# A change to a kernel

A Trainium2 kernel in raw Bass. Each change is traced through the code before it is run; then its result is given, and at the end why.

## The inputs

From the reference program:

~~~python
D_MODEL = 1024
BATCH = 1
SEQ = 1024
DEPTH = 1
DEC_BATCH = 8
DEC_SEQ = 16
PAST_LEN = 512
CHUNK = 64
QUERY_BLOCK = CHUNK
N_HEADS = 8
HEAD_DIM = 64
ATT_WIDTH = N_HEADS * HEAD_DIM
N_IDX_HEADS = 8
IDX_DIM = 64
MAX_TOPK = 256
D_RNN = D_MODEL
N_RNN_BLOCKS = 8
RNN_BLOCK = D_RNN // N_RNN_BLOCKS
CONV_WIDTH = 4
LRU_C = 8.0
N_GROUPS = 4
EXPERTS_PER_GROUP = 4
N_EXPERTS = N_GROUPS * EXPERTS_PER_GROUP
TOP_K_EXPERTS = 2
D_EXPERT = 256
ROPE_THETA = 10000.0
LN_EPS = 1e-5
DN_ALPHA = (2.0 * DEPTH) ** 0.25
DN_BETA = (8.0 * DEPTH) ** -0.25
SPLITS = (ATT_WIDTH, ATT_WIDTH, ATT_WIDTH, N_IDX_HEADS * IDX_DIM, IDX_DIM, N_IDX_HEADS,
          D_RNN, D_RNN, D_MODEL, D_MODEL)
D_IN_PROJ = int(sum(SPLITS))
SPLIT_POINTS = tuple(int(v) for v in np.cumsum(SPLITS)[:-1])
kernel_name = 'hybrid_dsa_rglru_hmoe_stream'
~~~

The reference program's inputs, by name, type and shape:

~~~text
x_prompt: float32 [1, 1024, 1024]
x_sample: float32 [8, 16, 1024]
cache_k: float32 [1, 8, 512, 8, 64]
cache_v: float32 [1, 8, 512, 8, 64]
cache_k_idx: float32 [1, 8, 512, 64]
state_conv: float32 [1, 8, 3, 1024]
state_h: float32 [1, 8, 1024]
w_in: float32 [1, 1024, 6216]
conv_w: float32 [1, 4, 1024]
conv_b: float32 [1, 1024]
w_rg_a: float32 [1, 8, 128, 128]
b_rg_a: float32 [1, 1024]
w_rg_x: float32 [1, 8, 128, 128]
b_rg_x: float32 [1, 1024]
lru_lambda: float32 [1, 1024]
w_branch_attn: float32 [1, 512, 1024]
w_branch_rnn: float32 [1, 1024, 1024]
w_out: float32 [1, 1024, 1024]
ln1_g: float32 [1, 1024]
ln1_b: float32 [1, 1024]
w_router_group: float32 [1, 1024, 4]
b_router_group: float32 [1, 4]
w_router_expert: float32 [1, 1024, 16]
b_router_expert: float32 [1, 16]
w_gate_up: float32 [1, 16, 1024, 512]
w_down: float32 [1, 16, 256, 1024]
ln2_g: float32 [1, 1024]
ln2_b: float32 [1, 1024]
~~~

## The kernel

This version passes the check below. Parts that the changes do not touch are left out, as marked.

~~~python
import numpy as np
import concourse.bass as bass
from concourse import mybir
D = 1024
KB = D // 128
PROMPT, BATCH_S, SEQ_S, PAST = 1024, 8, 16, 512
TP = PROMPT // 128
TOK = PROMPT + BATCH_S * SEQ_S
TT = TOK // 128
H, HD = 8, 64
CHUNK = 64
LS = PAST + SEQ_S
LK = PAST + 128
NSEL_P, NSEL_S = 256, LS // 4
RB, RC = 3, TOK // 3
E, DE = 16, 256
MS = 192
MR = MS // 2
MT_MAX = TOK // MS
ALPHA = 2.0 ** 0.25
# ... lines 21 to 24 left out
CHUNKS = [("qi", 1536, 256), ("qi", 1792, 256), ("kw", 2048, 72), ("q", 0, 256), ("q", 256, 256),
# ... lines 26 to 34 left out
    cs = np.concatenate([cos, cos, -sin, sin], axis=1).reshape(TT, 128, 4 * half)
# ... lines 36 to 45 left out
def build(nc, I, O):
    f32, f32r, bf16, i32 = mybir.dt.float32, mybir.dt.float32r, mybir.dt.bfloat16, mybir.dt.int32
    ALU, ACT, AX = mybir.AluOpType, mybir.ActivationFunctionType, mybir.AxisListType
    def sb(name, shape, at, dt=f32):
        return nc.alloc_sbuf_tensor_at(name, shape, dt, offset=at)
    sem_names = {}
    def sem(name):
        sem_names[name] = nc.alloc_semaphore(name)
        return sem_names[name]
    def wait(eng, s, v):
        if not isinstance(v, int) or v > 0:
            eng.wait_ge(s, v)
# ... lines 58 to 67 left out
    MISC = small("misc", [128, 128 + 128 + 8 + 20 + 1])
# ... lines 69 to 71 left out
    VEC = small("channel_vectors", [128, KB, NV])
    HB = small("half_gate_biases", [128, KB, 2])
# ... lines 74 to 81 left out
    NMX = small("minus_row_max", [128, 8 * H + BATCH_S])
    SUMS = small("row_sum", [128, 8 * H + BATCH_S])
# ... lines 84 to 86 left out
    IDENT = MISC[:, 0:128]
    SAMEQ = MISC[:, 128:256]
    OFB = MISC[:, 256:264]
    PRIO = MISC[:, 264:284]
    XHo = A1
    XLo = XHo + 36864
    R2 = XLo + 36864
# ... lines 94 to 97 left out
    END = 229344
# ... lines 99 to 112 left out
    SC = sb("scores", [128, o + LK], R5)
# ... lines 114 to 166 left out
    OUTC = sb("conv_and_h_out", [128, KB, 36], A1 - 1152)
    OUTR = sb("conv_and_h_rows", [36, D], R2 + 4608)
    XC = sb("conv_out", [128, TOK], R2)
    TA = sb("gate_a", [128, TOK], R2 + 4608)
    AA = sb("decay", [128, TOK], R2 + 9216)
    HH = sb("hidden", [128, TOK], R2 + 13824)
    RNH0 = sb("rnn_hi_0", [128, 4, TOK], R2, f32r)
    RNH1 = sb("rnn_hi_1", [128, 4, TOK], W0, f32r)
# ... lines 175 to 181 stand in the diff
    C0 = M2 + 16384
    RLG = sb("router", [128, KB, 20], C0)
# ... lines 184 to 186 left out
    G1 = sb("g1", [128, 12, TT], C0 + 6848)
    BEFORE = sb("earlier_tokens", [128, 128], A0)
    ONES = sb("ones", [128, 128], A0 + 512)
    ST = sb("ln_stats", [128, TT, 54], A0 + 1024)
    SLOTF = sb("slot_f32", [128, 2, TT], A0 + 2976)
    SLOT = sb("slot", [128, 2, TT], A0 + 3072, i32)
    EOFF = sb("expert_offset", [128, 2, E], A0 + 3168)
    NMAXF = sb("largest_expert_f32", [128, 1], A0 + 3296)
    NMAX = sb("largest_expert", [128, 1], A0 + 3328, i32)
    M3 = C0 + 9216
# ... lines 197 to 202 stand in the diff
    HE = sb("expert_hidden", [128, 2, 2, MS], R2 + 47104)
    SE = sb("expert_silu", [128, 2, 2, MS], R2 + 50176)
    assert R2 + 50176 + 3072 <= M2
# ... lines 206 to 211 left out
    WG_D = I["w_gate_up"].rearrange("e (k p) n -> e p k n", p=128)
    WD_D = I["w_down"].rearrange("e (k p) n -> e p k n", p=128)
    PS = nc.alloc_psum_tensor("psum", [128, 8, 512], f32)
    s_ablk = sem("ablk")
# ... lines 216 to 219 left out
    s_co = sem("co")
# ... lines 221 to 235 left out
    s_gate = sem("gate")
# ... lines 237 to 243 left out
    s_lnp = sem("lnp")
    s_max = sem("max")
    s_mhi = sem("mhi")
    s_st = sem("states_stored")
# ... lines 248 to 255 stand in the diff
    s_ot = sem("ot")
    s_out = sem("out")
# ... lines 258 to 264 left out
    s_rdve = sem("rdve")
# ... lines 266 to 276 left out
    s_set = sem("set")
    s_setup = sem("setup")
    s_sp = sem("sp")
    s_spv = sem("spv")
    s_std = sem("std")
    s_var = sem("var")
    s_vblk = sem("vblk")
# ... lines 284 to 298 left out
    s_x1 = sem("x1")
    s_xc = sem("xc")
    s_xh = sem("x_hi_ready")
    s_xin = [sem(f"xin{i}") for i in range(3)]
# ... lines 303 to 314 stand in the diff
    s_x1t = sem("x1_T_stored")
    s_ln = sem("ln_centred")
    s_lgp = sem("router_products")
    s_lgt = sem("logits_T_stored")
# ... lines 319 to 323 left out
    s_gl = [sem(f"w_gate_up_loaded_{i}") for i in range(2)]
    s_dl = [sem(f"w_down_loaded_{i}") for i in range(2)]
# ... lines 326 to 338 left out
    s_comb = sem("expert_out_added")
# ... lines 340 to 351 stand in the diff
        return w.rearrange("(k p) n -> p k n", p=128)[:, k0:k0 + nk, c0:c0 + 128]
    pieces = []
    for n in range(KB):
        pieces += [w_cols(I["w_in"], 0, 4, COL["ga"] + 128 * n), w_cols(I["w_in"], 4, 4, COL["ga"] + 128 * n)]
# ... lines 356 to 359 left out
    for n in range(KB):
        for c in ("xr", "gr"):
            pieces += [w_cols(I["w_in"], 0, 4, COL[c] + 128 * n), w_cols(I["w_in"], 4, 4, COL[c] + 128 * n)]
    M2_0 = len(pieces)
# ... lines 364 to 372 stand in the diff
        blocks += [("ga", n, 2 * n, 2)]
    for n in range(KB):
        blocks += [("ba", n, BA_0 + n, 1)]
    for n in range(KB):
# ... lines 377 to 384 stand in the diff
    def storing(gi):
        return CHUNKS[gi // TT][0] in ("k", "kw")
# ... lines 387 to 394 left out
    DOTS = [(t, k0, n, h) for (t, k0, n) in UNITS for h in range(H)]
# ... lines 396 to 402 stand in the diff
            return s_set, 3 * (i + 1)
        return s_rused, len([1 for _, _, p0, n in blocks for q in range(p0, p0 + n - 1) if q <= p])
    def reads_until(i, eng):
        return len([b for b in blocks[:i + 1] if reader[b[0]] == eng])
    def mm3(out, ah, al, bh, bl, first, last):
        nc.tensor.matmul(out, ah, bh, start=first, stop=False)
        nc.tensor.matmul(out, al, bh, start=False, stop=False)
        return nc.tensor.matmul(out, ah, bl, start=False, stop=last)
    def wk(name):
        return I["w_in"].rearrange("(k p) n -> p k n", p=128)
    def x_rows(t):
        return I["x_prompt"][128 * t:128 * t + 128, :] if t < TP else I["x_sample"]
# ... lines 415 to 448 left out
        hot, before = (G16[:, 2, :, :], G16[:, 4, :, :]), G16[:, 6, :, :]
# ... lines 450 to 467 left out
    with nc.Block() as block:
        @block.sync
        def _(sp):
# ... lines 471 to 556 left out
            for p_ in range(BA_0, NPIECE):
# ... lines 558 to 560 left out
                if p_ - BA_0 < KB:
                    n = p_ - BA_0
                    wait(sp, s_vblk, n - 1)
                    sp.dma_start(GL[:, n % 2, :], GA_D[n]).then_inc(s_gld[n % 2], 16)
                if R_0 <= p_ < M2_0 and (p_ - R_0) % 4 == 1:
                    n = (p_ - R_0) // 4
# ... lines 567 to 594 stand in the diff
                sp.dma_start(O[name], OUTR[r0:r0 + n, :]).then_inc(s_st, 16)
# ... lines 596 to 647 left out
        def _(pool):
            g = nc.gpsimd
            step = [0]
            def link(ins):
                step[0] += 1
                ins.then_inc(s_pool, 1)
                pool.wait_ge(s_pool, step[0])
# ... lines 655 to 694 left out
            def split_piece(p_):
# ... lines 696 to 699 left out
                g.tensor_tensor(RLO[:, p_ % 2, :, :], RRAW[:, p_ % 2, :, :],
                                RHI[:, p_ % 2, :, :].bitcast(f32), ALU.subtract).then_inc(s_rlo, 1)
            for p_ in range(BA_0):
                split_piece(p_)
            pool.wait_ge(s_set, 3 * KB)
# ... lines 705 to 707 left out
            for t in range(TP):
                wait(pool, s_qk, H * (t - 1))
                for r in range(2):
                    rs = slice(64 * r, 64 * r + 64)
                    last = g.tensor_copy(QZ[t % 2][rs, :, :].rearrange("p (k r) n -> p k r n", r=2)[:, :, r, :],
                                         QT[rs, :, 128 * t:128 * t + 128])
# ... lines 714 to 719 stand in the diff
                g.memset(XG[:, 0, 0, :], 0.0).then_inc(s_oz, 1)
# ... lines 721 to 746 left out
        def _(pe):
            mm, tr = nc.tensor.matmul, nc.tensor.transpose
# ... lines 749 to 804 left out
            for c, (name, c0, w) in enumerate(CHUNKS):
                for t in range(TT):
# ... lines 807 to 814 left out
                    ts = slice(128 * t, 128 * t + 128)
# ... lines 816 to 821 left out
            def feature_block(i):
                kind, n, p0, np_ = blocks[i]
                if i >= 2:
                    j = i - 2
                    if reader[blocks[j][0]] == "act":
                        pe.wait_ge(s_ablk, reads_until(j, "act"))
                    else:
# ... lines 829 to 836 stand in the diff
                    p_ = p0 + pc
                    pe.wait_ge(s_rlo, p_ + 1)
                    for c in range(RB):
                        cs = slice(RC * c, RC * c + RC)
                        for k in range(4):
                            kk = 4 * pc + k
                            if kind == "ba":
# ... lines 844 to 853 stand in the diff
                            last.then_inc(s_set, 1)
                    if pc < np_ - 1:
                        last.then_inc(s_rused, 1)
                if kind == "gr":
                    pe.wait_ge(s_xc, n + 1)
                    pe.wait_ge(s_wrg, 32 * (n + 1))
                    for gt in range(2):
                        for c in range(RB):
                            j = 6 * n + 3 * gt + c
# ... lines 863 to 884 stand in the diff
                feature_block(i)
            pe.wait_ge(s_ablk, KB)
# ... lines 887 to 926 left out
            for i in range(BATCH_S + 3):
# ... lines 928 to 948 left out
                if 0 <= i - 1 < BATCH_S:
# ... lines 950 to 955 left out
                    for hp in range(4):
                        rows = slice(32 * hp, 32 * hp + 32)
# ... lines 958 to 960 left out
                if 0 <= i - 2 < BATCH_S:
# ... lines 962 to 965 left out
                    for hp in range(4):
                        rows = slice(32 * hp, 32 * hp + 32)
                        for k in range(5):
                            v = VC[:, b_ % 2, k, 128 * hp:128 * hp + 128] if k < 4 else V[:, TP, 128 * hp:128 * hp + 128]
                            last = mm(PS[rows, 6, 0:128], PTD[:, k, rows], v, start=k == 0, stop=k == 4)
                    last.then_inc(s_dav, 1)
# ... lines 972 to 998 stand in the diff
            pe.wait_ge(s_cnt, 1)
            mm(PS[:, 5, 0:TT * E], BEFORE[:, :], G16[:, 5, :, :].rearrange("p t e -> p (t e)"), start=True, stop=False)
            mm(PS[:, 5, 0:TT * E], ONES[:, :], G16[:, 6, :, :].rearrange("p t e -> p (t e)"), start=False, stop=True)
            mm(PS[:, 5, TT * E:TT * E + E], ONES[:, :], G16[:, 7, 0, :], start=True, stop=True).then_inc(s_pos, 1)
            def turn(i, par):
                e = 2 * i + par
                pe.wait_ge(s_xgl[par], 16 * i + 16)
# ... lines 1006 to 1013 left out
            def gate_up(wg, xgt, bank):
                for m in range(4):
                    for k in range(KB):
                        last = mm(PS[:, bank + m // 2, MS * (m % 2):MS * (m % 2) + MS], wg[:, k, 128 * m:128 * m + 128],
                                  xgt[:, k, :], start=k == 0, stop=k == KB - 1)
# ... lines 1019 to 1025 stand in the diff
                    if m == 1:
                        last.then_inc(s_gg, 1)
# ... lines 1028 to 1030 left out
                pe.wait_ge(s_dl[par], 16 * i + 16)
# ... lines 1032 to 1049 left out
            with pe.If(overflowing(pe)):
                with pe.Fori(0, E * (MT_MAX - 1)) as tile:
                    pe.wait_ge(s_ol, tile * 48 + 48)
                    for s in range(4):
                        for k in range(2):
                            for h in range(2):
# ... lines 1056 to 1073 stand in the diff
            step = [0]
            def link(ins):
                step[0] += 1
                ins.then_inc(s_act, 1)
                act.wait_ge(s_act, step[0])
            def high_chunk(c, half):
                w, ks = CHUNKS[c][2], slice(4 * half, 4 * half + 4)
                act.wait_ge(s_wraw[half], 16 * (c + 1))
                wait(act, s_za, TT * (c - 1))
                a_(WH[:, c % 2, ks, 0:w], WRAW[:, half, :, 0:w], ACT.Copy).then_inc(s_wh, 1)
            for i in range(XT0):
# ... lines 1085 to 1087 left out
                t, hf = divmod(i, 2)
# ... lines 1089 to 1200 left out
            for i in range(BATCH_S + 3):
# ... lines 1202 to 1216 left out
                if i < BATCH_S:
                    for hp in (0, 2):
# ... lines 1219 to 1221 left out
                        a_(KTD[:, i % 2, hp, :], PS[:, 4, :], ACT.Copy).then_inc(s_kctev[0], 1)
                if 0 <= i - 1 < BATCH_S:
# ... lines 1224 to 1228 left out
                    a_(PD[:, b_ % 2, :], PS[:, 0:2, :].rearrange("p a b -> p (a b)")[:, 0:LK], ACT.Exp,
                       bias=NMX[:, a:a + 1], scale=HD ** -0.5, accum_out=SUMS[:, a:a + 1]).then_inc(s_dexp, 1)
                if 0 <= i - 2 < BATCH_S:
                    b_ = i - 2
                    a = TP * H + b_
                    act.wait_ge(s_dav, b_ + 1)
# ... lines 1235 to 1240 stand in the diff
                        cs = slice(RC * c, RC * c + RC)
                        act.wait_ge(s_set, 3 * i + c + 1)
                        ps = bank_of(i, c)
                        if kind == "gb":
                            if c == 0:
                                wait(act, s_vblk, KB + n)
# ... lines 1247 to 1261 stand in the diff
                                if n == 0:
                                    act.wait_ge(s_xp0, 1)
                            if c < RB - 1:
                                a_(XP[:, 3 + RC * c:3 + RC * c + RC], ps, ACT.Copy)
# ... lines 1266 to 1270 left out
                    if kind != "xr":
                        last.then_inc(s_ablk, 1)
                    else:
                        link(last)
                        nw = PROMPT + BATCH_S * 19
                        a_(ACC[:, 0:nw], XP[:, 0:nw], ACT.Identity, scale=VEC[:, n, 0:1],
                           bias=VEC[:, n, 4:5]).then_inc(s_ablk, 1)
                if kind == "gr":
                    for gt, dst in ((0, TA), (1, TI)):
                        for c in range(RB):
# ... lines 1281 to 1284 left out
                            last = a_(dst[:, RC * c:RC * c + RC], PS[:, 6 + j % 2, 0:RC], ACT.Tanh, scale=0.5,
                                      bias=HB[:, n, gt:gt + 1])
                            last.then_inc(s_gate, 1)
                    act.wait_ge(s_gate, 6 * n + 6)
# ... lines 1289 to 1291 left out
                    act.wait_ge(s_rdve, 5 * n + 2)
                    a_(TA[:, :], TA[:, :], ACT.Sqrt, scale=0.25).then_inc(s_ract, 1)
                    if n == KB - 1:
                        for k in range(KB):
                            if k == 0:
                                act.wait_ge(s_rdve, 5 * KB)
                                act.wait_ge(s_co, KB)
                            dst = (RNH0 if k < 4 else RNH1)[:, k % 4, :]
# ... lines 1300 to 1323 stand in the diff
            act.wait_ge(s_rdif, 1)
            a_(G4[:, 2, :, :], G4[:, 1, :, :], ACT.Exp).then_inc(s_rtx, 1)
# ... lines 1326 to 1328 left out
            def store_turned_rows(i, par):
                e = 2 * i + par
                for q in range(4):
# ... lines 1332 to 1334 left out
                    a_(XGT[:, par, 2 * q:2 * q + 2, :], PS[:, 4 + q % 2, 0:2 * MS].rearrange("p (k n) -> p k n", k=2),
                       ACT.Copy).then_inc(s_xgt, 1)
            def expert_silu(i, par, last_one=False):
# ... lines 1338 to 1340 left out
                a_(SE[:, par, :, :], PS[:, 2 * par, 0:2 * MS].rearrange("p (k n) -> p k n", k=2),
                   ACT.Silu).then_inc(s_silu, 1)
# ... lines 1343 to 1345 left out
            for par in range(2):
# ... lines 1347 to 1349 left out
                for t in range(5 * par, TT if par else 5):
                    a_(YACC[:, t, :], YACC[:, t, :], ACT.Copy, scale=ALPHA).then_inc(s_alpha, 1)
            with act.Fori(1, E // 2 - 1) as i:
                expert_silu(i, 0)
                expert_silu(i, 1)
            expert_silu(E // 2 - 1, 0)
# ... lines 1356 to 1374 stand in the diff
            v = nc.vector
            step = [0]
            def link(ins):
                step[0] += 1
                ins.then_inc(s_dve, 1)
                dve.wait_ge(s_dve, step[0])
            for i in range(XT0):
                dve.wait_ge(s_xh, i + 1)
                t, hf = divmod(i, 2)
                ks, ts = slice(4 * hf, 4 * hf + 4), slice(128 * t, 128 * t + 128)
                v.tensor_tensor(XL[:, ks, ts], PS[:, i % 4, :].rearrange("p (k n) -> p k n", k=4),
                                XH[:, ks, ts].bitcast(f32), ALU.subtract).then_inc(s_xl, 1)
# ... lines 1387 to 1543 left out
            for i, (kind, n, p0, np_) in enumerate(blocks):
                if kind == "ba":
                    for c in range(RB):
                        cs = slice(RC * c, RC * c + RC)
# ... lines 1548 to 1551 left out
                    last.then_inc(s_vblk, 1)
                if kind == "br":
                    if n == KB - 1:
                        for k in range(KB - 1):
                            dve.wait_ge(s_mhi, k + 1)
                            v.tensor_tensor(ML[:, k, :], MERG[:, k, :], MH[:, k, :].bitcast(f32), ALU.subtract).then_inc(s_msp, 1)
                    for c in range(RB):
                        cs = slice(RC * c, RC * c + RC)
                        dve.wait_ge(s_set, 3 * i + c + 1)
                        if c == 0:
                            dve.wait_ge(s_ablk, reads_until(i - 1, "act"))
                        link(v.tensor_tensor(SG[:, cs], bank_of(i, c), SG[:, cs], ALU.mult))
# ... lines 1564 to 1569 stand in the diff
                if kind == "ba" and n == KB - 1:
                    v.memset(XP[:, 0:3], 0.0).then_inc(s_xp0, 1)
                if kind == "xr":
# ... lines 1573 to 1575 left out
                    dve.wait_ge(s_ablk, reads_until(i, "act"))
# ... lines 1577 to 1585 left out
                if kind == "gr":
# ... lines 1587 to 1599 left out
                    v.tensor_tensor_scan(HH[:, :], AA[:, :], XC[:, :], 0.0, ALU.mult, ALU.add).then_inc(s_rdve, 1)
                    dve.wait_ge(s_rdve, 5 * n + 3)
                    dve.wait_ge(s_ablk, reads_until(i, "act"))
                    v.tensor_copy(OUTC[:, n, 27:28], HH[:, PROMPT - 1:PROMPT])
                    v.tensor_copy(OUTC[:, n, 28:36], HH[:, PROMPT:].rearrange("p (b q) -> p b q", b=BATCH_S)[:, :, 15]).then_inc(s_rdve, 1)
                    v.tensor_tensor(RNN[:, n, :], RNN[:, n, :], HH[:, :], ALU.mult).then_inc(s_rdve, 1)
                    if n == KB - 1:
                        for k in range(KB):
# ... lines 1608 to 1647 stand in the diff
            route(dve, v, link)
            dve.wait_ge(s_slot, 1)
            def expert_hidden(i, par):
                e = 2 * i + par
# ... lines 1652 to 1654 left out
                v.tensor_tensor(HE[:, par, :, :], PS[:, 2 * par + 1, 0:2 * MS].rearrange("p (k n) -> p k n", k=2),
                                SE[:, par, :, :], ALU.mult).then_inc(s_he, 1)
                for j in range(4):
                    h, nn = divmod(j, 2)
                    dve.wait_ge(s_dn, 4 * e + j + 1)
                    if j == 0:
                        wait(dve, s_yst[par], 16 * i)
                    v.tensor_copy(YE[:, par, h, 512 * nn:512 * nn + 512], PS[0:MR, 6 + j % 2, :]).then_inc(s_ye, 1)
            expert_hidden(0, 0)
            expert_hidden(0, 1)
            with dve.Fori(1, E // 2) as i:
                expert_hidden(i, 0)
# ... lines 1667 to 1676 stand in the diff
            for t in range(TT):
                y = YACC[:, t, :]
                dve.wait_ge(s_first, t + 1)
                v.scalar_tensor_tensor(y, YG[:, t % 4, 1, :], G1[:, 10, t:t + 1], y, ALU.mult, ALU.add).then_inc(s_comb, 1)
                dve.wait_ge(s_comb, t + 1)
# ... lines 1682 to 1690 stand in the diff
    "x_prompt": (PROMPT, D), "x_sample": (128, D), "cache_k": (BATCH_S, PAST, 512), "cache_v": (BATCH_S, PAST, 512),
    "cache_k_idx": (BATCH_S, PAST, 64), "state_conv": (24, D), "state_h": (8, D), "w_in": (D, ZIN),
    "conv_w": (4, D), "conv_b": (1, D), "w_rg_a": (8, 128, 128), "b_rg_a": (1, D), "w_rg_x": (8, 128, 128),
    "b_rg_x": (1, D), "lru_lambda": (1, D), "w_branch_attn": (512, D), "w_branch_rnn": (D, D), "w_out": (D, D),
# ... lines 1695 to 1705 left out
def kernel(**inputs):
# ... lines 1707 to 1709 left out
    arrays, I, O = {}, {}, {}
    data = {k: np.ascontiguousarray(np.asarray(inputs[k]).reshape(s)) for k, s in _DEPTH_FREE.items()}
    data.update(host_constants())
    for name, a in data.items():
        arrays["in_" + name] = a
        I[name] = nc.dram_tensor("in_" + name, a.shape, mybir.dt.from_np(a.dtype), kind="ExternalInput").ap()
    for name, shape, _ in _OUTPUTS:
        O[name] = nc.dram_tensor("out_" + name, shape, mybir.dt.float32, kind="ExternalOutput").ap()
# ... lines 1718 to 1720 left out
~~~

## The check

Each version is built for the chip and then run in the instruction-level simulator with its race detector on. The run must end, and the outputs must be finite and agree with the reference within bounds. A version can fail by a data race, a semaphore race, a deadlock, NaN or inf, wrong values, a read of memory that it has not written, or a refusal by the build. The simulator fills memory that was never written with NaN and refuses most reads of bytes that still belong to an earlier tile.

## Change 1, to the kernel above

~~~diff
--- before.py
+++ after.py
@@ -175,7 +175,8 @@
     MH = sb("merged_hi", [128, KB, TOK], XHo, f32r)
     ML = sb("merged_lo", [128, KB, TOK], R2 + 18432, f32r)
     YACC = sb("y", [128, TT, D], XLo)
-    MT = sb("mix_T", [128, TOK], R2)
+    WC = 256
+    NWC = D // WC
     X1T = sb("x1_T", [128, KB, TOK], R2 + 18432)
     LGT = sb("logits_T", [20, TOK], R2 + 8704)
     LNP = sb("ln_params", [128, 4, D], M2)
@@ -197,6 +198,10 @@
     WG = [sb(f"w_gate_up_{i}", [128, KB, 2 * DE], a) for i, a in enumerate((M3, XHo))]
     WD = [sb(f"w_down_{i}", [128, 2, D], M3 + 16384 + 8192 * i) for i in range(2)]
     assert M3 + 16384 + 8192 * 2 <= END
+    WOH = sb("w_out_hi", [128, 2, KB, WC], M3, f32r)
+    WOL = sb("w_out_lo", [128, 2, KB, WC], M3 + 16384, f32r)
+    WOR = [sb(f"w_out_raw_{i}", [128, KB, WC], a) for i, a in enumerate((XLo + 7 * 4096, M3 + 32768))]
+    assert M3 + 32768 + 8192 <= END
     XG = sb("expert_rows", [MR, 2, 2, D], R2)
     XGT = sb("expert_rows_T", [128, 2, KB, MS], R2 + 18432)
     YE = sb("expert_out", [MR, 2, 2, D], R2 + 30720)
@@ -248,8 +253,8 @@
     s_misc = sem("misc_loaded")
     s_mix = sem("mix")
     s_msp = sem("msp")
-    s_mt = sem("mt")
-    s_mxt = sem("mxt")
+    s_wor = [sem(f"w_out_loaded_{i}") for i in range(2)]
+    s_mxp = sem("w_out_products")
     s_oc = sem("oc")
     s_on = sem("on")
     s_or = sem("or")
@@ -303,12 +308,14 @@
     s_xl = sem("x_lo_ready")
     s_xp0 = sem("xp0")
     s_xps = sem("x_transposed")
-    s_xres = sem("xres")
+    s_xres = [sem(f"residual_loaded_{i}") for i in range(2)]
     s_y = sem("y")
     s_za = sem("za")
     s_zev = sem("zev")
     s_zt = sem("zt")
     s_ztev = sem("ztev")
+    s_woh = sem("w_out_high_ready")
+    s_wol = sem("w_out_low_ready")
     s_fill = sem("base_rows_cleared")
     s_zero = sem("zeros_set")
     s_x1p = sem("x1_transposed")
@@ -340,12 +347,9 @@
     s_oz = sem("overflow_zeros_set")
     s_of = sem("overflow_rows_cleared")
     s_ol = sem("overflow_tile_loaded")
-    s_oxt = sem("overflow_rows_transposed")
-    s_ox = sem("overflow_rows_T_stored")
-    s_og = sem("overflow_gate_up_products")
-    s_os = sem("overflow_silu_ready")
+    s_op = sem("overflow_tensor_steps")
+    s_oa = sem("overflow_scalar_steps")
     s_oh = sem("overflow_hidden_ready")
-    s_od = sem("overflow_down_products")
     s_oy = sem("overflow_out_ready")
     s_ost = sem("overflow_out_stored")
     def w_cols(w, k0, nk, c0):
@@ -364,9 +368,6 @@
     for n in range(KB):
         pieces += [w_cols(I["w_in"], 0, 4, COL["gb"] + 128 * n), w_cols(I["w_in"], 4, 4, COL["gb"] + 128 * n),
                    w_cols(I["w_branch_rnn"], 0, 4, 128 * n), w_cols(I["w_branch_rnn"], 4, 4, 128 * n)]
-    MX_0 = len(pieces)
-    for n in range(KB):
-        pieces += [w_cols(I["w_out"], 0, 4, 128 * n), w_cols(I["w_out"], 4, 4, 128 * n)]
     NPIECE = len(pieces)
     blocks = []
     for n in range(KB):
@@ -377,8 +378,6 @@
         blocks += [("xr", n, R_0 + 4 * n, 2), ("gr", n, R_0 + 4 * n + 2, 2)]
     for n in range(KB):
         blocks += [("gb", n, M2_0 + 4 * n, 2), ("br", n, M2_0 + 4 * n + 2, 2)]
-    for n in range(KB):
-        blocks += [("mx", n, MX_0 + 2 * n, 2)]
     bidx = {(kind, n): i for i, (kind, n, _, _) in enumerate(blocks)}
     def bank_of(i, c):
         return PS[:, 3 * (i % 2) + c, 0:RC]
@@ -396,7 +395,7 @@
     ND = len(DOTS)
     XT0 = 2 * TT
     DVE_SPLITS = 4
-    reader = {"ga": "act", "ba": "dve", "xr": "act", "gr": "act", "gb": "act", "br": "dve", "mx": "act"}
+    reader = {"ga": "act", "ba": "dve", "xr": "act", "gr": "act", "gb": "act", "br": "dve"}
     def piece_done(p):
         i = max(i for i, b in enumerate(blocks) if b[2] <= p)
         if p == blocks[i][2] + blocks[i][3] - 1:
@@ -567,28 +566,34 @@
                     wait(sp, s_rg, 6 * n)
                     sp.dma_start(WRG[:, 0, :], I["w_rg_a"][n]).then_inc(s_wrg, 16)
                     sp.dma_start(WRG[:, 1, :], I["w_rg_x"][n]).then_inc(s_wrg, 16)
-                q = p_ - MX_0
-                if q == 1:
-                    sp.wait_ge(s_set, 3 * (bidx["br", KB - 1] + 1))
-                if 1 <= q <= 3:
-                    for t in range(3 * (q - 1), 3 * q):
-                        sp.dma_start(YACC[:, t, :], x_rows(t)).then_inc(s_xres, 16)
-                if q == 4:
-                    sp.wait_ge(s_vblk, 2 * KB)
-                    sp.dma_start(BEFORE[:, :], I["c_before"]).then_inc(s_lnp, 16)
-                    with nc.allow_non_contiguous_dma(reason="router weights have short rows"):
-                        for c_, name, w in ((0, "w_router_group", 4), (4, "w_router_expert", 16)):
-                            sp.dma_start(RLG[:, :, c_:c_ + w], I[name].rearrange("(k p) n -> p k n", p=128)).then_inc(s_lnp, 16)
-                if 5 <= q <= 8:
-                    name = ("ln1_g", "ln1_b", "ln2_g", "ln2_b")[q - 5]
-                    sp.dma_start(LNP[:, q - 5, :], I[name].broadcast_to([128, D])).then_inc(s_lnp, 16)
-                if 9 <= q <= 12:
-                    ks = slice(2 * (q - 9), 2 * (q - 9) + 2)
-                    sp.dma_start(WG[0][:, ks, :], WG_D[0][:, ks, :]).then_inc(s_gl[0], 16)
-                if 13 <= q <= 14:
-                    sp.dma_start(WD[q - 13][:, :, :], WD_D[q - 13]).then_inc(s_dl[q - 13], 16)
+            sp.wait_ge(s_set, 3 * (bidx["gb", KB - 1] + 1))
+            def load_w_out(c):
+                for q in range(2):
+                    sp.dma_start(WOR[c > 0][:, 4 * q:4 * q + 4, :],
+                                 I["w_out"].rearrange("(k p) n -> p k n", p=128)[:, 4 * q:4 * q + 4, WC * c:WC * c + WC]
+                                 ).then_inc(s_wor[c > 0], 16)
+            load_w_out(0)
+            for t in range(TT - 2):
+                sp.dma_start(YACC[:, t, :], x_rows(t)).then_inc(s_xres[0], 16)
             sp.wait_ge(s_set, 3 * len(blocks))
-            sp.dma_start(WG[1][:, :, :], WG_D[1]).then_inc(s_gl[1], 16)
+            load_w_out(1)
+            for t in range(TT - 2, TT):
+                sp.wait_ge(s_wol, 2)
+                sp.dma_start(YACC[:, t, :], x_rows(t)).then_inc(s_xres[1], 16)
+            sp.wait_ge(s_vblk, 2 * KB)
+            sp.dma_start(BEFORE[:, :], I["c_before"]).then_inc(s_lnp, 16)
+            with nc.allow_non_contiguous_dma(reason="router weights have short rows"):
+                for c_, name, w in ((0, "w_router_group", 4), (4, "w_router_expert", 16)):
+                    sp.dma_start(RLG[:, :, c_:c_ + w], I[name].rearrange("(k p) n -> p k n", p=128)).then_inc(s_lnp, 16)
+            for j, name in enumerate(("ln1_g", "ln1_b", "ln2_g", "ln2_b")):
+                sp.dma_start(LNP[:, j, :], I[name].broadcast_to([128, D])).then_inc(s_lnp, 16)
+            for c in range(2, NWC):
+                sp.wait_ge(s_wol, 2 * c)
+                load_w_out(c)
+            sp.wait_ge(s_mxp, TT * NWC)
+            for e in range(2):
+                sp.dma_start(WG[e][:, :, :], WG_D[e]).then_inc(s_gl[e], 16)
+                sp.dma_start(WD[e][:, :, :], WD_D[e]).then_inc(s_dl[e], 16)
             sp.wait_ge(s_or, 2)
             for name, r0, n in (("new_conv_prompt", 0, 3), ("new_conv_sample", 3, 24), ("new_h_prompt", 27, 1),
                                 ("new_h_sample", 28, 8)):
@@ -714,6 +719,12 @@
                 last.then_inc(s_qz, 1)
             for p_ in range(BA_0, NPIECE):
                 split_piece(p_)
+            for c in range(1, NWC):
+                for q in range(2):
+                    ks = slice(4 * q, 4 * q + 4)
+                    pool.wait_ge(s_woh, 2 * c + q + 1)
+                    g.tensor_tensor(WOL[:, c % 2, ks, :], WOR[1][:, ks, :], WOH[:, c % 2, ks, :].bitcast(f32),
+                                    ALU.subtract).then_inc(s_wol, 1)
             pool.wait_ge(s_slot, 1)
             with pool.If(overflowing(pool)):
                 pool.wait_ge(s_st, 16 * 4)
@@ -829,8 +840,6 @@
                         pe.wait_ge(s_vblk, reads_until(j, "dve"))
                 if kind == "br" and n == 0:
                     pe.wait_ge(s_rnh, KB)
-                if kind == "mx" and n == 0:
-                    pe.wait_ge(s_msp, KB)
                 if kind == "g0" and n == 0:
                     pe.wait_ge(s_x1l, 2 * TT)
                 for pc in range(np_):
@@ -844,10 +853,8 @@
                                 bh, bl = AH[:, k, cs], AL[:, k, cs]
                             elif kind == "br":
                                 bh, bl = (RNH0 if pc == 0 else RNH1)[:, k, cs], RNL[:, kk, cs]
-                            elif kind in ("ga", "gb", "xr", "gr"):
+                            else:
                                 bh, bl = XH[:, kk, cs], XL[:, kk, cs]
-                            else:
-                                bh, bl = MH[:, kk, cs], ML[:, kk, cs]
                             last = mm3(bank_of(i, c), RHI[:, p_ % 2, k, :], RLO[:, p_ % 2, k, :], bh, bl,
                                        kk == 0, kk == 4 * np_ - 1)
                         if pc == np_ - 1:
@@ -863,22 +870,6 @@
                             wait(pe, s_gate, j - 1)
                             mm(PS[:, 6 + j % 2, 0:RC], WRG[:, gt, :], XC[:, RC * c:RC * c + RC],
                                start=True, stop=True).then_inc(s_rg, 1)
-                if kind == "mx":
-                    for t in range(TT):
-                        j = TT * n + t
-                        if t // 3 < RB - 1:
-                            pe.wait_ge(s_mt, (RB - 1) * n + t // 3 + 1)
-                        else:
-                            pe.wait_ge(s_ablk, reads_until(i, "act"))
-                        if j == 0:
-                            pe.wait_ge(s_gate, 6 * KB)
-                        wait(pe, s_mix, j - 1)
-                        tr(PS[:, 6 + j % 2, 0:128], MT[:, 128 * t:128 * t + 128], IDENT).then_inc(s_mxt, 1)
-                if kind == "mx" and n == KB - 1:
-                    pe.wait_ge(s_mix, TT * KB)
-                    for k in range(KB):
-                        last = tr(PS[0:36, 6 + k // 4, 128 * (k % 4):128 * (k % 4) + 128], OUTC[:, k, :], IDENT)
-                    last.then_inc(s_oc, 1)
             pe.wait_ge(s_zev, NG)
             pe.wait_ge(s_ztev, NTURN)
             for i in range(KB):
@@ -972,27 +963,49 @@
             pe.wait_ge(s_al, TP + BATCH_S)
             for i in range(KB, len(blocks)):
                 feature_block(i)
+            pe.wait_ge(s_co, KB)
+            pe.wait_ge(s_rdve, 5 * KB)
+            pe.wait_ge(s_vblk, 2 * KB)
+            for k in range(KB):
+                last = tr(PS[0:36, 6 + k // 4, 128 * (k % 4):128 * (k % 4) + 128], OUTC[:, k, :], IDENT)
+            last.then_inc(s_oc, 1)
+            def turn_x1(t):
+                pe.wait_ge(s_x1, t + 1)
+                for hf in range(2):
+                    j = 2 * t + hf
+                    wait(pe, s_x1t, j - 1)
+                    for k in range(4):
+                        kk = 4 * hf + k
+                        last = tr(PS[:, 4 + j % 2, 128 * k:128 * k + 128], YACC[:, t, 128 * kk:128 * kk + 128], IDENT)
+                    last.then_inc(s_x1p, 1)
             def router(c):
                 pe.wait_ge(s_x1t, 6 * (c + 1))
                 wait(pe, s_lgt, c - 1)
+                if c == 0:
+                    pe.wait_ge(s_or, 2)
                 for k in range(KB):
-                    last = mm(PS[0:20, 4 + c % 2, 0:RC], RLG[:, k, :], X1T[:, k, RC * c:RC * c + RC],
+                    last = mm(PS[0:20, 6 + c % 2, 0:RC], RLG[:, k, :], X1T[:, k, RC * c:RC * c + RC],
                               start=k == 0, stop=k == KB - 1)
                 last.then_inc(s_lgp, 1)
+            for c in range(NWC):
+                for t in range(TT):
+                    j = TT * c + t
+                    wait(pe, s_mix, j - 3)
+                    ts = slice(128 * t, 128 * t + 128)
+                    for k in range(KB):
+                        if t == 0 and k % 4 == 0:
+                            pe.wait_ge(s_wol, 2 * c + k // 4 + 1)
+                        if j == 0 and k in (0, KB - 1):
+                            pe.wait_ge(s_msp, KB - 1 if k == 0 else KB)
+                        last = mm3(PS[:, j % 4, 0:WC], MH[:, k, ts], ML[:, k, ts], WOH[:, c % 2, k, :],
+                                   WOL[:, c % 2, k, :], k == 0, k == KB - 1)
+                    last.then_inc(s_mxp, 1)
             for t in range(TT):
-                pe.wait_ge(s_x1, t + 1)
-                for hf in range(2):
-                    j = 2 * t + hf
-                    wait(pe, s_x1t, j - 3)
-                    for k in range(4):
-                        kk = 4 * hf + k
-                        last = tr(PS[:, j % 4, 128 * k:128 * k + 128], YACC[:, t, 128 * kk:128 * kk + 128], IDENT)
-                    last.then_inc(s_x1p, 1)
+                turn_x1(t)
                 if t in (3, 6):
                     router(t // 3 - 1)
             router(RB - 1)
             pe.wait_ge(s_lgt, RB)
-            pe.wait_ge(s_or, 2)
             for t in range(TT):
                 last = tr(PS[:, 6, 20 * t:20 * t + 20], LGT[:, 128 * t:128 * t + 128], IDENT[0:20, 0:20])
             last.then_inc(s_lgr, 1)
@@ -1019,7 +1032,7 @@
                     yield m, last
             def expert_products(i, par, last_one=False):
                 e = 2 * i + par
-                pe.wait_ge(s_gl[par], 16 * i + (16 if par else 64))
+                pe.wait_ge(s_gl[par], 16 * i + 16)
                 pe.wait_ge(s_xgt, 4 * e + 4)
                 wait(pe, s_he, e - 1)
                 for m, last in gate_up(WG[par], XGT[:, par, :, :], 2 * par):
@@ -1056,18 +1069,18 @@
                                 c = MS * k + MR * h
                                 last = tr(PS[:, 4 + s, c:c + MR],
                                           XG[:, 0, h, 128 * (2 * s + k):128 * (2 * s + k) + 128], IDENT[0:MR, 0:MR])
-                    last.then_inc(s_oxt, 1)
-                    pe.wait_ge(s_ox, tile + 1)
+                    last.then_inc(s_op, 1)
+                    pe.wait_ge(s_oa, tile * 2 + 1)
                     for _, last in gate_up(WG[0], XGT[:, 0, :, :], 0):
                         pass
-                    last.then_inc(s_og, 1)
+                    last.then_inc(s_op, 1)
                     pe.wait_ge(s_oh, tile + 1)
                     for j in range(4):
                         h, nn = divmod(j, 2)
                         for k in range(2):
                             last = mm(PS[0:MR, 4 + j, :], HE[:, 0, k, MR * h:MR * h + MR],
                                       WD[0][:, k, 512 * nn:512 * nn + 512], start=k == 0, stop=k == 1)
-                    last.then_inc(s_od, 1)
+                    last.then_inc(s_op, 1)
         @block.scalar
         def _(act):
             a_ = nc.scalar.activation
@@ -1235,6 +1248,14 @@
                     act.wait_ge(s_drs, b_ + 1)
                     wait(act, s_dotr, b_ - 1)
                     a_(OD[:, b_ % 2, :], PS[:, 6, 0:128], ACT.Copy, scale=RSUM[:, a:a + 1]).then_inc(s_don, 1)
+            def high_w_out(c):
+                for q in range(2):
+                    ks = slice(4 * q, 4 * q + 4)
+                    act.wait_ge(s_wor[c > 0], 32 * max(c, 1))
+                    if c == 0:
+                        act.wait_ge(s_set, 3 * len(blocks))
+                    wait(act, s_mxp, TT * (c - 1))
+                    a_(WOH[:, c % 2, ks, :], WOR[c > 0][:, ks, :], ACT.Copy).then_inc(s_woh, 1)
             for i, (kind, n, p0, np_) in list(enumerate(blocks))[KB:]:
                 if reader[kind] == "act":
                     for c in range(RB):
@@ -1247,15 +1268,6 @@
                             last = a_(SG[:, cs], ps, ACT.Sigmoid)
                         elif kind == "gr":
                             last = a_(RNN[:, n, cs], ps, ACT.Gelu_apprx_tanh)
-                        elif kind == "mx":
-                            wait(act, s_mxt, TT * (n - 1) + 3 * c + 3)
-                            last = a_(MT[:, cs], ps, ACT.Copy)
-                            if c < RB - 1:
-                                last.then_inc(s_mt, 1)
-                        elif kind in ("g0", "g1"):
-                            if c == 0:
-                                wait(act, s_vblk, reads_until(i - 1, "dve"))
-                            last = a_(HS[:, cs], ps, ACT.Silu)
                         elif kind == "xr":
                             if c == 0:
                                 wait(act, s_co, n)
@@ -1300,24 +1312,34 @@
                             a_(dst, RNN[:, k, :], ACT.Copy).then_inc(s_rh, 1)
                 if kind == "gb" and n == KB - 1:
                     for k in range(KB):
+                        if k == KB - 1:
+                            high_w_out(0)
                         act.wait_ge(s_vblk, 2 * KB - (KB - 1 - k))
                         if k == 0:
                             act.wait_ge(s_set, 3 * i + 3)
                         a_(MH[:, k, :], MERG[:, k, :], ACT.Copy).then_inc(s_mhi, 1)
-                if kind == "mx" and n == KB - 1:
-                    act.wait_ge(s_oc, 1)
-                    for hf in range(2):
-                        a_(OUTR[:, 512 * hf:512 * hf + 512], PS[0:36, 6 + hf, :], ACT.Copy).then_inc(s_or, 1)
-                    act.wait_ge(s_var, 1)
-                    a_(ST[:, :, 50:51], ST[:, :, 49:50], ACT.Sqrt, bias=MISC[:, 284:285]).then_inc(s_std, 1)
+            act.wait_ge(s_oc, 1)
+            for hf in range(2):
+                a_(OUTR[:, 512 * hf:512 * hf + 512], PS[0:36, 6 + hf, :], ACT.Copy).then_inc(s_or, 1)
+            for c in range(1, NWC):
+                high_w_out(c)
             def store_logits(c):
                 act.wait_ge(s_lgp, c + 1)
-                a_(LGT[:, RC * c:RC * c + RC], PS[0:20, 4 + c % 2, 0:RC], ACT.Copy).then_inc(s_lgt, 1)
+                a_(LGT[:, RC * c:RC * c + RC], PS[0:20, 6 + c % 2, 0:RC], ACT.Copy).then_inc(s_lgt, 1)
+            def deviation(t):
+                act.wait_ge(s_var, t + 1)
+                a_(ST[:, t, 50:51], ST[:, t, 49:50], ACT.Sqrt, bias=MISC[:, 284:285]).then_inc(s_std, 1)
+            for t in range(3):
+                deviation(t)
             for j in range(2 * TT):
                 t, hf = divmod(j, 2)
+                if hf == 0 and t + 3 < TT:
+                    deviation(t + 3)
                 act.wait_ge(s_x1p, j + 1)
+                if j == 0:
+                    act.wait_ge(s_mxp, TT * NWC)
                 a_(X1T[:, 4 * hf:4 * hf + 4, 128 * t:128 * t + 128],
-                   PS[:, j % 4, :].rearrange("p (k n) -> p k n", k=4), ACT.Copy).then_inc(s_x1t, 1)
+                   PS[:, 4 + j % 2, :].rearrange("p (k n) -> p k n", k=4), ACT.Copy).then_inc(s_x1t, 1)
                 if j in (9, 15):
                     store_logits(j // 6 - 1)
             store_logits(RB - 1)
@@ -1356,19 +1378,19 @@
             expert_silu(E // 2 - 1, 1, True)
             with act.If(overflowing(act)):
                 with act.Fori(0, E * (MT_MAX - 1)) as tile:
-                    act.wait_ge(s_oxt, tile + 1)
+                    act.wait_ge(s_op, tile * 3 + 1)
                     for s in range(4):
                         last = a_(XGT[:, 0, 2 * s:2 * s + 2, :], PS[:, 4 + s, 0:2 * MS].rearrange("p (k n) -> p k n", k=2),
                                   ACT.Copy)
-                    last.then_inc(s_ox, 1)
-                    act.wait_ge(s_og, tile + 1)
-                    a_(SE[:, 0, :, :], PS[:, 0, 0:2 * MS].rearrange("p (k n) -> p k n", k=2), ACT.Silu).then_inc(s_os, 1)
+                    last.then_inc(s_oa, 1)
+                    act.wait_ge(s_op, tile * 3 + 2)
+                    a_(SE[:, 0, :, :], PS[:, 0, 0:2 * MS].rearrange("p (k n) -> p k n", k=2), ACT.Silu).then_inc(s_oa, 1)
             for t in range(TT + 2):
                 if t < TT:
                     act.wait_ge(s_yg[t % 4], 32 * (t // 4 + 1))
                     a_(YG[:, t % 4, 0, :], YG[:, t % 4, 0, :], ACT.Copy, scale=G1[:, 9, t:t + 1]).then_inc(s_alpha, 1)
                 if t >= 2:
-                    act.wait_ge(s_var, t)
+                    act.wait_ge(s_var, TT + t - 1)
                     a_(ST[:, t - 2, 50:51], ST[:, t - 2, 49:50], ACT.Sqrt, bias=MISC[:, 284:285]).then_inc(s_std, 1)
         @block.vector
         def _(dve):
@@ -1564,6 +1586,11 @@
                         last = v.tensor_tensor(MERG[:, n, cs], MERG[:, n, cs], SG[:, cs], ALU.add)
                     last.then_inc(s_vblk, 1)
                     if n == KB - 1:
+                        for q in range(2):
+                            ks = slice(4 * q, 4 * q + 4)
+                            dve.wait_ge(s_woh, q + 1)
+                            v.tensor_tensor(WOL[:, 0, ks, :], WOR[0][:, ks, :], WOH[:, 0, ks, :].bitcast(f32),
+                                            ALU.subtract).then_inc(s_wol, 1)
                         for k in range(KB - 1, KB):
                             dve.wait_ge(s_mhi, k + 1)
                             v.tensor_tensor(ML[:, k, :], MERG[:, k, :], MH[:, k, :].bitcast(f32), ALU.subtract).then_inc(s_msp, 1)
@@ -1608,40 +1635,42 @@
                             dve.wait_ge(s_rh, k + 1)
                             hi = (RNH0 if k < 4 else RNH1)[:, k % 4, :]
                             v.tensor_tensor(RNL[:, k, :], RNN[:, k, :], hi.bitcast(f32), ALU.subtract).then_inc(s_rnh, 1)
-                if kind == "mx":
-                    if n == 0:
-                        dve.wait_ge(s_xres, 16 * TT)
-                    def block_stats(j):
-                        n_, t_ = divmod(j, TT)
-                        dve.wait_ge(s_mix, j + 1)
-                        return v.bn_stats(ST[:, t_, 6 * n_:6 * n_ + 6], YACC[:, t_, 128 * n_:128 * n_ + 128])
-                    for t in range(TT):
-                        j = TT * n + t
-                        dve.wait_ge(s_mxt, j + 1)
-                        v.scalar_tensor_tensor(YACC[:, t, 128 * n:128 * n + 128], YACC[:, t, 128 * n:128 * n + 128], ALPHA,
-                                               PS[:, 6 + j % 2, 0:128], ALU.mult, ALU.add).then_inc(s_mix, 1)
-                        if j >= 1:
-                            block_stats(j - 1)
-            link(block_stats(TT * KB - 1))
-            for t in range(TT):
-                last = v.bn_aggr(ST[:, t, 48:50], ST[:, t, 0:48])
-            last.then_inc(s_var, 1)
             v.memset(ONES[:, :], 1.0)
             v.tensor_scalar(EOFF[:, 0, :], PRIO[:, 0:E], -float(MS), float(E * MS), ALU.mult, ALU.add)
             rest = TOK - MS
-            link(v.tensor_scalar(EOFF[:, 1, :], PRIO[:, 0:E], -float(rest - MS), float(E * rest - MS),
-                                 ALU.mult, ALU.add))
-            dve.wait_ge(s_std, 1)
-            link(v.reciprocal(ST[:, :, 51:52], ST[:, :, 50:51]))
-            dve.wait_ge(s_lnp, 16 * 7)
-            for t in range(TT + 1):
-                if t < TT:
-                    v.scalar_tensor_tensor(YACC[:, t, :], YACC[:, t, :], ST[:, t, 48:49], LNP[:, 0, :], ALU.subtract,
-                                           ALU.mult).then_inc(s_ln, 1)
-                if t >= 1:
-                    dve.wait_ge(s_ln, t)
-                    v.scalar_tensor_tensor(YACC[:, t - 1, :], YACC[:, t - 1, :], ST[:, t - 1, 51:52], LNP[:, 1, :], ALU.mult,
-                                           ALU.add).then_inc(s_x1, 1)
+            v.tensor_scalar(EOFF[:, 1, :], PRIO[:, 0:E], -float(rest - MS), float(E * rest - MS), ALU.mult, ALU.add)
+            dve.wait_ge(s_xres[0], 16 * (TT - 2))
+            def block_stats(j):
+                c, t = divmod(j, TT)
+                dve.wait_ge(s_mix, j + 1)
+                return v.bn_stats(ST[:, t, 6 * c:6 * c + 6], YACC[:, t, WC * c:WC * c + WC])
+            def finish_norm(t):
+                y = YACC[:, t, :]
+                dve.wait_ge(s_std, t + 1)
+                v.reciprocal(ST[:, t, 51:52], ST[:, t, 50:51])
+                link(v.scalar_tensor_tensor(y, y, ST[:, t, 48:49], LNP[:, 0, :], ALU.subtract, ALU.mult))
+                v.scalar_tensor_tensor(y, y, ST[:, t, 51:52], LNP[:, 1, :], ALU.mult, ALU.add).then_inc(s_x1, 1)
+            for c in range(NWC):
+                for t in range(TT):
+                    j = TT * c + t
+                    dve.wait_ge(s_mxp, j + 1)
+                    if j == TT - 2:
+                        dve.wait_ge(s_xres[1], 16 * 2)
+                    y = YACC[:, t, WC * c:WC * c + WC]
+                    v.scalar_tensor_tensor(y, y, ALPHA, PS[:, j % 4, 0:WC], ALU.mult, ALU.add).then_inc(s_mix, 1)
+                    if c < NWC - 1:
+                        if j >= 1:
+                            block_stats(j - 1)
+                        continue
+                    if t == 0:
+                        block_stats(j - 1)
+                        dve.wait_ge(s_lnp, 16 * 7)
+                    link(block_stats(j))
+                    v.bn_aggr(ST[:, t, 48:50], ST[:, t, 0:6 * NWC]).then_inc(s_var, 1)
+                    dve.wait_ge(s_var, t + 1)
+                    if t >= 1:
+                        finish_norm(t - 1)
+            finish_norm(TT - 1)
             dve.wait_ge(s_lgr, 1)
             link(v.tensor_tensor(LG[:, :, :], PS[:, 6, 0:20 * TT].rearrange("p (t n) -> p t n", n=20),
                                  RBIAS[:, :].unsqueeze(1).broadcast_to([128, TT, 20]), ALU.add))
@@ -1667,10 +1696,10 @@
                 expert_hidden(i, 1)
             with dve.If(overflowing(dve)):
                 with dve.Fori(0, E * (MT_MAX - 1)) as tile:
-                    dve.wait_ge(s_os, tile + 1)
+                    dve.wait_ge(s_oa, tile * 2 + 2)
                     v.tensor_tensor(HE[:, 0, :, :], PS[:, 1, 0:2 * MS].rearrange("p (k n) -> p k n", k=2),
                                     SE[:, 0, :, :], ALU.mult).then_inc(s_oh, 1)
-                    dve.wait_ge(s_od, tile + 1)
+                    dve.wait_ge(s_op, tile * 3 + 3)
                     for j in range(4):
                         h, nn = divmod(j, 2)
                         v.tensor_copy(YE[:, 0, h, 512 * nn:512 * nn + 512], PS[0:MR, 4 + j, :]).then_inc(s_oy, 1)
@@ -1682,9 +1711,9 @@
                 v.bn_stats(ST[:, t, 0:6], YACC[:, t, 0:512])
                 link(v.bn_stats(ST[:, t, 6:12], YACC[:, t, 512:1024]))
                 v.bn_aggr(ST[:, t, 48:50], ST[:, t, 0:12]).then_inc(s_var, 1)
-                dve.wait_ge(s_var, t + 2)
+                dve.wait_ge(s_var, TT + t + 1)
                 link(v.scalar_tensor_tensor(y, y, ST[:, t, 48:49], LNP[:, 2, :], ALU.subtract, ALU.mult))
-                dve.wait_ge(s_std, t + 2)
+                dve.wait_ge(s_std, TT + t + 1)
                 link(v.reciprocal(ST[:, t, 51:52], ST[:, t, 50:51]))
                 v.scalar_tensor_tensor(y, y, ST[:, t, 51:52], LNP[:, 3, :], ALU.mult, ALU.add).then_inc(s_y, 1)
 _DEPTH_FREE = {
~~~

### Trace

1. Hunks in order.
   - `MT` goes; `WC=256` and `NWC=4` come. `WOH`, `WOL` and `WOR[0..1]` are placed at M3, M3+16384, XLo+28672 and M3+32768.
   - Semaphores: `s_wor[2]`, `s_mxp`, `s_xres[2]`, `s_woh`, `s_wol`, `s_op`, `s_oa`.
   - The "mx" pieces and blocks go.
   - Sync: w_out loads, residual loads, then layer norm parameters and expert weights. Pool: `WOL` for chunks 1 to 3.
   - PE: the mx block goes; OUTC transposes, products in banks 0 to 3, x1 turns in banks 4 and 5, router in banks 6 and 7.
   - Overflow path: counters merged.
   - Scalar: `high_w_out`, `deviation`. Vector: `WOL` chunk 0, residual add, statistics, `finish_norm`.

2. Space. `WOR[0]` has 8·256·4 = 8192 bytes at XLo+28672, so it ends at XLo+36864. That is exactly YACC tiles 7 and 8 (TT = 9). `WOH` is 2·8·256·4 = 16384 bytes and `WOL` the same, ending at M3+32768; `WOR[1]` ends at M3+40960, which the new assert covers. What lived above M3 during the feature blocks stands in lines left out, so nothing is concluded there.

3. `load_w_out(0)` waits for `s_set` of the last gb block. Does anything still read XL after that? Of the feature blocks only ga, gb, xr and gr use XL, and gb KB-1 is the last of them; br uses RNH and RNL. Tiles 0 to 6 of YACC are covered by the same wait.

4. Can the scalar engine hang at `high_w_out(0)`? It sits before the k = 7 copy and waits for `s_wor[0]` at 32 and `s_set` at 3·len(blocks). The last br block needs bank releases and pieces, none of which come from `s_mhi` 8. Vector's subtractions for k = 0..6 need only `s_mhi` 7, already issued. It proceeds.

5. OUTC transposes use banks 6 and 7. The removed `s_gate` wait had protected them. `s_rdve` at 5·KB stands in for it: the scan chain on vector follows scalar's tanh reads of those banks. `s_vblk` at 2·KB says the last br products have been read, and vector itself waited on `s_ablk` before, so banks 0 to 5 are free for the products too.

6. Product ring. j = 0..3 write banks 0..3; j = 4 waits for `s_mix` 1, so the bank-0 reader is done. Last: j = 35 waits for 32, the read of j = 31, same bank 3. Operands are MH [128,128] and WOH [128,256]; the output is 1 KiB in one 2 KiB bank. `s_msp` 7 before k = 0 and 8 before k = 7 match the order of ML's writes.

7. Slots of WOH and WOL. `high_w_out(2)` waits for `s_mxp` 9, after chunk 0's products, before rewriting slot 0; Pool's chunk 2 waits for `s_woh` 5, which follows. The reload of `WOR[1]` for c = 2 waits for `s_wol` 4, a count of all four earlier increments. These counts are right in total.

8. Who increments `s_wol`? Vector does it twice for chunk 0 (`dve.wait_ge(s_woh, q + 1)` ... `.then_inc(s_wol, 1)`), and Pool does it for chunks 1 to 3. The waits at 1 and 2 (PE `2 * c + k // 4 + 1` with c = 0, and sync `sp.wait_ge(s_wol, 2)`) mean vector's pair. Is Pool's first increment ordered after that pair?

9. Follow Pool backwards. `pool.wait_ge(s_woh, 3)` needs scalar's `high_w_out(1)`. Scalar gets there after the k = 7 copy (`s_vblk` 2·KB), `s_oc` and `s_wor[1]` at 32; the `s_mxp` wait is `TT * 0`, which `wait` drops. `s_oc` comes from PE after `s_co`, `s_rdve` and `s_vblk`. `s_wor[1]` comes from `load_w_out(1)`, which sync issues after `s_set` and before its `s_wol` wait.

10. Vector raises `s_vblk` to 2·KB before its two WOL subtractions, so that value orders nothing about them. No line in Pool's chain waits for `s_wol`, or for anything later than `s_vblk` on vector. Vector's increments 1 and 2 and Pool's increment for chunk 1 are therefore unordered. The Trainium skill's overview page says that engines run in parallel and synchronize only through semaphores.

11. Consequence: a value of 2 can be vector q = 0 plus Pool q = 0. Sync could then load YACC tile 7 over `WOR[0]` while vector's q = 1 still reads it, and PE could read `WOL[:, 0, 4:7]` unwritten. In likely timing vector wins, since Pool's chain is longer, yet nothing enforces it. The wait can be met by different increments.

12. Norm pipeline. `deviation(0..2)` need `s_var` 3. At t = 4 vector's `finish_norm(3)` needs `s_std` 4, given by `deviation(3)` before scalar's first `s_x1p` wait. At t = 5 `finish_norm(4)` needs `deviation(4)`, after `s_x1p` 2, so after PE's j = 35, which needs `s_mix` 32; vector reached that at t = 4. The last turn follows the same way. No cycle appears.

13. Router: `router(0)` after `turn_x1(3)` needs `s_x1t` 6, and scalar has stored j = 0..5 without `s_lgp`; its `store_logits(0)` comes after j = 9. Bank 6 waits for `s_or` 2. Satisfied.

14. Tail counts. Statistics 0:24 fit before 48. The final `s_var` is TT+t+1 and scalar waits for `TT + t - 1` at t−2, the same count. `s_op` takes three increments a tile (waits 3·tile+1, +2, +3); `s_oa` takes two. WG and WD loads wait for all 36 products, and `s_gl` rises 16 for each load.

15. Weighing: the counts, rings and banks close. The `s_wol` semaphore is raised by two engines with no order between vector's pair and Pool's first increment, while PE and sync wait at 1 and 2. The absence of order holds on every schedule, so a race detector should report it whatever the timing. The forecast is a semaphore race on `s_wol`; an unseen overlap above M3 remains the lesser doubt.

Verdict before the run: it fails with a semaphore race (chance of passing: 25 in 100).

### Result

The version failed with a semaphore race.

~~~text
SemaphoreRace: Pool (I-1953) increments semaphore 212:w_out_low_ready from 2 to 3 and is not ordered after PE (I-9795)'s wait for it >= 1, which can be met by DVE (I-15394) (incremented it to 1) and also by this update: on hardware the wait may pass after either.
~~~

## Trying a fix

Steps 8 to 11 found this fault. The message's update from 2 to 3 is Pool's first subtraction for chunk 1; PE's wait for at least 1 means DVE's first for chunk 0. A repair can order Pool's increments after both of DVE's.

~~~diff
--- before.py
+++ after.py
@@ -720,4 +720,5 @@
             for p_ in range(BA_0, NPIECE):
                 split_piece(p_)
+            pool.wait_ge(s_wol, 2)
             for c in range(1, NWC):
                 for q in range(2):
~~~

Pool cannot supply the 2 it now waits for, so only DVE's pair can. Its increments 3 to 8 then follow both, and the waits of PE and sync at 1 and 2 become unambiguous. No cycle should arise: DVE's pair needs scalar's chunk 0 halves, which need no later Pool work. The remaining risk is a fault that this one hid, likely an overlap of WOH or WOL with buffers placed in left-out lines. Chance of passing: 80 in 100.

The patched version passed the check.

The run confirms that the added wait removes the reported race and that no second fault shows in the simulator; the patched version was not run on a chip. It cures the fault: 2 can come from vector's pair alone, so the waits of PE and sync at 1 and 2 are safe. It gives up Pool's chance to start chunk 1 before that pair ends. A separate semaphore for chunk 0 would also serve.

## Why change 1 failed

For a wait for at least a count, on a semaphore that every increment raises by 1, an increment that it did not count must be ordered after the wait or after the increments that it counted. Pool's update from 2 to 3 was ordered after neither. Before the change `s_wol` did not exist: the w_out pieces went through Pool's `split_piece`, which raises `s_rlo`.

A chip could be harmed (not run). With vector's first plus Pool's first, the value 2 lets PE read `WOL[:, 0, 4:7, :]` before it is written.

The trace in hindsight. The trace's forecast was right. Steps 8 to 10 decided it: two incrementers, Pool's chain traced back, and `s_vblk` placed before the subtractions.

Step 11 is false in "load YACC tile 7 over `WOR[0]` while vector's q = 1 still reads it". With WC = 256 one k takes 1024 bytes, so q = 1 (k 4 to 7) reads `WOR[0]` bytes 4096 to 8191, which are tile 8. Tile 7 covers k 0 to 3. Sync's second wait has the same value, so it is tile 8 that can be loaded while q = 1 still reads it.

Steps 2 and 15 left memory above M3 open, since those lines are left out. The patched version's pass settles that for the simulator only.

To carry over. When a change splits the increments of one semaphore between two engines, take each wait in turn and check that every increment it does not count is ordered after the wait or after the increments it counts. A total that adds up does not show it.
